# A change to a kernel

A Trainium2 kernel in raw Bass. Each change is traced through the code before it is run; then its result is given, and at the end why.

## The inputs

From the reference program:

~~~python
D_MODEL = 1024
BATCH = 1
SEQ = 512
DEPTH = 1
DEC_BATCH = 8
DEC_SEQ = 8
PAST_LEN = 4096
PAGE_SIZE = 128
CONV_CH = D_MODEL // 2
CONV_WIDTH = 31
N_HEADS = 8
HEAD_DIM = (D_MODEL // 2) // N_HEADS
ATT_W = N_HEADS * HEAD_DIM
N_IDX_HEADS = 8
IDX_DIM = 64
IDX_TOPK_MAX = 256
Q_BLOCK = 128
N_GROUPS = 4
EXPERTS_PER_GROUP = 8
N_EXPERTS = N_GROUPS * EXPERTS_PER_GROUP
TOP_K_IN_GROUP = 2
D_EXPERT = D_MODEL // 4
PLE_DIM = 256
LN_EPS = 1e-5
DEEPNORM_ALPHA = (2.0 * DEPTH) ** 0.25
DEEPNORM_BETA = (8.0 * DEPTH) ** -0.25
IDX_SCALE = (N_IDX_HEADS * IDX_DIM) ** -0.5
IN_SIZES = (CONV_CH, CONV_CH, ATT_W, ATT_W, ATT_W, N_IDX_HEADS * IDX_DIM, IDX_DIM, N_IDX_HEADS, D_MODEL, D_MODEL)
IN_COLS = sum(IN_SIZES)
IN_SPLITS = tuple(int(c) for c in np.cumsum(IN_SIZES)[:-1])
kernel_name = 'hybrid_conv_dsa_hmoe_deepnorm_step'
~~~

The reference program's inputs, by name, type and shape:

~~~text
x_prompt: float32 [1, 512, 1024]
x_sample: float32 [8, 8, 1024]
cache_k: float32 [1, 320, 128, 8, 64]
cache_v: float32 [1, 320, 128, 8, 64]
cache_kidx: float32 [1, 320, 128, 64]
state_conv: float32 [1, 8, 30, 512]
page_table: int32 [8, 32]
p_prompt: float32 [1, 1, 512, 256]
p_sample: float32 [1, 8, 8, 256]
ln0_g: float32 [1024]
ln0_b: float32 [1024]
w_in: float32 [1, 1024, 5192]
b_gate: float32 [1, 2048]
conv_w: float32 [1, 31, 512]
conv_b: float32 [1, 512]
lnc_g: float32 [1, 512]
lnc_b: float32 [1, 512]
w_conv_out: float32 [1, 512, 1024]
w_attn_out: float32 [1, 512, 1024]
w_o: float32 [1, 1024, 1024]
ln1_g: float32 [1, 1024]
ln1_b: float32 [1, 1024]
w_rg: float32 [1, 1024, 4]
b_rg: float32 [1, 4]
w_re: float32 [1, 1024, 32]
b_re: float32 [1, 32]
w_eg: float32 [1, 32, 1024, 256]
w_eu: float32 [1, 32, 1024, 256]
w_ed: float32 [1, 32, 256, 1024]
w_pg: float32 [1, 1024, 1024]
w_pp: float32 [1, 256, 1024]
ln2_g: float32 [1, 1024]
ln2_b: float32 [1, 1024]
~~~

## The kernel

This version passes the check below. Parts that the changes do not touch are left out, as marked.

~~~python
from contextlib import ExitStack
import numpy as np
import concourse.bass as bass
from concourse import mybir
F32 = mybir.dt.float32
I32 = mybir.dt.int32
U32 = mybir.dt.uint32
ALU = mybir.AluOpType
ACT = mybir.ActivationFunctionType
AX = mybir.AxisListType
P = 128
D = 1024
KC = D // P
NP = 512
NB, NQ = 8, 8
NS = NB * NQ
N = NP + NS
# ... lines 18 to 20 left out
NT = len(TILES)
# ... lines 22 to 25 left out
PAGES, PG, NPOOL = 32, 128, 320
# ... lines 27 to 31 left out
NG, EG, NE, F = 4, 8, 32, 256
FC = F // P
PLE = 256
# ... lines 35 to 46 left out
GW = 256
WSLOTS = 3
RING = 4
TR = 4
# ... lines 51 to 57 stand in the diff
XEARLY = 3
YR = 4
def visit_blocks():
    lengths = [len(range(j, NVISIT, NSLOT)) for j in range(NSLOT)]
    return [sum(lengths[:q % NSLOT]) + q // NSLOT for q in range(NVISIT)]
VISITS = visit_blocks()
assert sorted(VISITS) == list(range(NVISIT)) and NVISIT * BLK >= 2 * N + NE * (BLK - 1)
def constants():
    i = np.arange(P)
    par, h, q = i // 64, (i // 8) % 8, i % 8
    rb, rq = (i // 8) % 8, i % 8
# ... lines 69 to 86 left out
    c["visit"] = np.broadcast_to(np.array(VISITS)[None, :], (P, NVISIT))
    c["pagecol"] = np.broadcast_to(np.arange(PAGES)[None, :], (P, PAGES))
    at, col, parts = 0, {}, []
# ... lines 90 to 145 left out
def merged(lead, rng):
    streams = {"sample": sample_jobs(), "prompt": prompt_jobs(), "branch": branch_jobs()}
    jobs, vector_order, ring, slots = [], [], [], []
# ... lines 149 to 252 left out
        elif kind in SCALAR:
# ... lines 254 to 265 left out
        elif kind in ("cv", "croot", "cn"):
            settle(lambda j: j[0] == "conv")
            vector(({"cv": "cstat", "croot": "cnorm", "cn": "csilu"}[kind], a[0]), done)
        elif kind in ("cbP", "cbS", "abP", "abT"):
            vector(job, done)
        elif kind in ("QK", "PT", "PV"):
# ... lines 272 to 277 left out
    while any(streams.values()):
        half = bool(jobs) and jobs[-1][0] == "qk" and jobs[-1][1] % 2 == 0
# ... lines 280 to 377 left out
assert LAST_USE == sorted(LAST_USE)
# ... lines 379 to 391 left out
CHUNKS = [(0, 80), (80, 160), (160, 224), (224, TOPS)]
# ... lines 393 to 401 left out
    PRODUCTS[_j] = range(_n, _n + _take)
    _n += _take
    _due -= _take
# ... lines 405 to 411 stand in the diff
    n = WSLOTS
    for k in range((NGR - BY_VECTOR) * GQ):
        g, j = divmod(k, GQ)
        at = place[("KQ", BY_VECTOR + g - 1, j)] if g else place[("QK", BY_VECTOR - 1)]
        while place[RINGED[LAST_USE[n - WSLOTS]]] < at:
# ... lines 417 to 423 left out
def program(nc, I, O, S):
    ctx = ExitStack()
    with ctx:
        KB = 256
        arena = ctx.enter_context(nc.sbuf_tensor("arena", [P, 207 * KB + 128], F32))
        top = [0]
        def view(at, shape):
            n = int(np.prod(shape))
            ap = arena[:, at:at + n]
            if len(shape) == 2:
                ap = ap.rearrange("p (a b) -> p a b", b=shape[1])
            elif len(shape) == 3:
                ap = ap.rearrange("p (a b c) -> p a b c", b=shape[1], c=shape[2])
            elif len(shape) == 4:
                ap = ap.rearrange("p (a b c d) -> p a b c d", b=shape[1], c=shape[2], d=shape[3])
            return ap
        def take(*shape):
            at = top[0]
            top[0] += (int(np.prod(shape)) + 7) // 8 * 8
            assert top[0] <= 207 * KB + 128, (shape, top[0] / KB)
            return view(at, shape)
        def sem(name):
            return ctx.enter_context(nc.semaphore(name))
# ... lines 447 to 455 left out
        ht_at = top[0]
        hT = take(KC, N)
        wring = take(WSLOTS, KC, GW)
        x_at = top[0]
        mixT = take(KC, N)
# ... lines 461 to 464 left out
        ki_at = top[0]
        kiT = [take(4, PAGES, PG // 2), view(ki_at - 4 * PAGES * PG // 2, (4, PAGES, PG // 2))]
        assert ki_at - 4 * PAGES * PG // 2 >= x_at + 2 * P * HD // KXP
        q_at = top[0]
# ... lines 469 to 478 left out
        assert 9 * D + GW <= 2 * CC * N + NT * H * HD + CC * NP + NP
# ... lines 480 to 498 left out
        pti = take(PAGES).bitcast(I32)
        pgi = take(2).bitcast(I32)
        kxi = take(2, KXP).bitcast(I32)
# ... lines 502 to 509 left out
        half_offs = take(2, 2, NS).bitcast(I32)
        b_end = top[0] = top[0] + 448
        tbuf_at = top[0]
        tbuf = take(TR, 512)
        kx = [view(at + i * P * HD // KXP, (P * HD // KXP,)) for at in (x_at, tbuf_at, work_at) for i in range(2)]
# ... lines 515 to 518 left out
        knew = view(b_end - CC * NS, (CC, NS))
# ... lines 520 to 522 left out
        pbias = [None] + [view(x_at + KC * N + at, (w,)) for at, w in ((0, 2 * P), (2 * P, 3 * P), (5 * P, 4 * P))]
# ... lines 524 to 526 left out
        unit_rows = view(ki_at, (2 * GQ, 2 * H * HD))
        hres = view(ki_at, (NT, D))
        acc = view(ki_at, (2, CLEN + PRE))
        prod = view(ki_at + 2 * (CLEN + PRE), (3, CLEN + PRE))
        hot_at = ki_at + 5 * (CLEN + PRE)
        assert hot_at + PAGES * 80 <= q_at
# ... lines 533 to 540 stand in the diff
        def region(at, end):
            at = [at]
            def get(*shape):
                a = at[0]
                at[0] += int(np.prod(shape))
# ... lines 546 to 559 stand in the diff
        def up_weights(e):
            return e[:, 0:2 * KC * F].rearrange("p (k h c) -> p k h c", k=KC, h=2)
# ... lines 562 to 571 stand in the diff
        hid = rk_(2, P)
        hidT = rk_(2, P)
        cmp_ = view(ki_at + NT * D, (NVISIT, NE))
# ... lines 575 to 585 stand in the diff
        rr = [rc(NT) for _ in range(12)]
# ... lines 587 to 610 stand in the diff
                return tbuf[0:rows, half // 2, half % 2 * GW:half % 2 * GW + width]
            return tbuf[0:rows, TNUM[job] % TR, 0:width]
# ... lines 613 to 618 stand in the diff
        norm_step = sem("norm_step")
        h_ready = sem("h_ready")
        var_ready = sem("var_ready")
        root_ready = sem("root_ready")
        h_out = [sem("h_out0"), sem("h_out1")]
        w_in_ = [sem(f"w_in{i}") for i in range(WSLOTS)]
# ... lines 625 to 634 left out
        taken = sem("taken")
# ... lines 636 to 679 left out
        wr_in = sem("wr_in")
        router_ready = sem("router_ready")
        rexp_done = sem("rexp_done")
        member_ready = sem("member_ready")
# ... lines 684 to 689 stand in the diff
        xt_drained = sem("xt_drained")
        u_full = sem("u_full")
        s_done = sem("s_done")
        a_done = sem("a_done")
        hid_ready = sem("hid_ready")
        y_full = sem("y_full")
        ht_full = sem("ht_full")
        ht_drained = sem("ht_drained")
        y_act = sem("y_act")
        y_out = [sem(f"y_out{i}") for i in range(YR)]
        ln2_in = sem("ln2_in")
# ... lines 701 to 703 left out
        y_ready = sem("y_ready")
# ... lines 705 to 712 left out
        def _(sp):
            sp.dma_start(pgi, I["pt_cols"]).then_inc(pages_in, 16)
            sp.dma_start(xt[0:NS, 0, :], I["x_sample"]).then_inc(x_in[0], 16)
            sp.dma_start(cst[:, 0:P], I["const"][:, 0:P]).then_inc(ident_in, 16)
            sp.dma_start(lng, I["ln0_g"].rearrange("(a d) -> a d", a=1).to_broadcast([P, D])).then_inc(norm_in, 16)
            sp.dma_start(lnb, I["ln0_b"].rearrange("(a d) -> a d", a=1).to_broadcast([P, D])).then_inc(norm_in, 16)
            def load_x(i):
                t = LN_ORDER[i]
                at, rows = TILES[t]
                src = I["x_prompt"][at:at + rows, :] if t < PT else I["x_sample"]
                sp.dma_start(xt[0:rows, i % 2, :], src).then_inc(x_in[i % 2], 16)
            def load_w(n):
                if n >= WSLOTS:
                    sp.wait_ge(full, LAST_USE[n - WSLOTS] + 1)
                at, cols = WGROUPS[n][:2]
                if len(WGROUPS[n]) == 4:
                    src = I["w_in"].rearrange("(p k) c -> p k c", k=KC)
                elif WGROUPS[n][4] == "w_pg":
                    src = I["w_pg"].rearrange("(p k) c -> p k c", k=KC)
                else:
# ... lines 733 to 744 stand in the diff
                sp.dma_start(S["h"][at:at + rows, :], ht[0:rows, i, :]).then_inc(h_out[i % 2], 16)
                if i + 2 < NT:
                    load_x(i + 2)
            sp.dma_start(O["conv_s"][:, 0:PRE - NQ, :], I["state"].rearrange("(b r) c -> b r c", b=NB)[:, NQ:, :]).then_inc(stdone, 16)
            def load_queries(k):
# ... lines 750 to 755 left out
                sp.dma_start(qb[:, k % GQ, :], S["q"][n:n + 1, :].to_broadcast([P, H * HD])).then_inc(qb_in[k % GQ], 16)
            for n in range(WSLOTS, len(WGROUPS)):
                for k in QUERIES_BEFORE[n]:
                    load_queries(k)
                if WGROUPS[n][2] == ("wo", 0, 0):
                    sp.wait_ge(full, after("cbS", 3, 1))
                    sp.dma_start(ptok, I["p_prompt"].rearrange("(t p) c -> p t c", p=P)).then_inc(p_in, 16)
                    sp.dma_start(ptoks[0:NS], I["p_sample"]).then_inc(p_in, 16)
                if WGROUPS[n][2] == ("wo", 1, 0):
                    sp.wait_ge(pv_done, NGR)
                    sp.dma_start(wo3, I["w_o"].rearrange("(k p) c -> p k c", p=P)[:, :, 3 * GW:]).then_inc(wo3_in, 16)
# ... lines 767 to 770 left out
                if WGROUPS[n][2] == ("pg", 0, 0):
                    sp.wait_ge(taken, TAKEN_AT[("abP", 3, 1)])
                    sp.wait_ge(st_out, 32 * NT)
                    sp.dma_start(lng1, I["ln1_g"].rearrange("(a d) -> a d", a=1).to_broadcast([P, D])).then_inc(ln_in, 16)
                    sp.dma_start(lnb1, I["ln1_b"].rearrange("(a d) -> a d", a=1).to_broadcast([P, D])).then_inc(ln_in, 16)
                    sp.dma_start(wr, I["w_r"].rearrange("(p k) c -> p k c", k=KC)).then_inc(wr_in, 16)
                    sp.dma_start(br, I["b_r"].rearrange("(a d) -> a d", a=1).to_broadcast([P, NG + NE])).then_inc(wr_in, 16)
                    sp.dma_start(pairid, I["pairid"]).then_inc(wr_in, 16)
# ... lines 779 to 781 left out
                    for m in range(n, n + WSLOTS):
                        load_w(m)
                    for t in range(PT - 1, NT):
                        at, rows = TILES[t]
# ... lines 786 to 799 stand in the diff
            for t in range(NT):
                load_y(t)
            for t in range(NT):
                at, rows = TILES[t]
                sp.wait_ge(y_ready, t + 1)
# ... lines 805 to 813 left out
        def _(pl):
            nc.gpsimd.memset(bias, 0.0).then_inc(vpad_ready, 1)
            nc.gpsimd.memset(qz, 0.0).then_inc(qz_clear, 1)
            pl.wait_ge(pages_in, 16)
            src = I["cache_kidx"].rearrange("a (j r) d -> (a j) (r d)", j=KXP)
            for i in range(2):
                for j in range(KXP):
                    m = i * KXP + j
                    if i == 0:
                        nc.gpsimd.tensor_scalar(kxi[:, :, j], pgi, KXP, j, ALU.mult, ALU.add).then_inc(kxi_ready, 1)
                        pl.wait_ge(kxi_ready, j + 1)
                    if m >= KXS:
                        o = m - KXS
                        pl.wait_ge(full, after("kxT", o // KXP, o % KXP, 1))
                    pl.indirect_dma_start(kx[m % KXS], None, src,
                                          bass.IndirectOffsetOnAxis(ap=kxi[:, i, j:j + 1], axis=0)
                                          ).then_inc(kx_in[m % KXS], 16)
            pl.wait_ge(full, after("sc", 1, 3, 3))
            nc.gpsimd.memset(gluP[:, :, 0:PRE], 0.0).then_inc(glu_ready, 1)
            pl.wait_ge(glu_ready, 1)
            def gated(c):
                pl.wait_ge(drained, after("aS", c // 2, c % 2))
# ... lines 836 to 839 left out
                pl.wait_ge(glu_ready, 1 + 3 * c + 2)
                nc.gpsimd.tensor_copy(gluS[:, c, :, PRE:], gs[:, c, :].rearrange("p (b q) -> p b q", b=NB)).then_inc(glu_ready, 1)
            def physical_rows(i):
                c0, c1 = CHUNKS[i]
                w = c1 - c0
                hot = view(hot_at, (PAGES, w))
                pl.wait_ge(page_ready, i + 1)
                n = 5 * i
                nc.gpsimd.tensor_tensor(hot, hot, ptf.unsqueeze(2).to_broadcast([P, PAGES, w]), ALU.mult).then_inc(hot_step, 1)
                half = PAGES // 2
                for j in range(4):
                    pl.wait_ge(hot_step, n + 1 + j)
                    nc.gpsimd.tensor_tensor(hot[:, 0:half], hot[:, 0:half], hot[:, half:2 * half], ALU.add).then_inc(hot_step, 1)
                    half //= 2
                pl.wait_ge(hot_step, n + 5)
                nc.gpsimd.tensor_tensor(lst[:, 2, c0:c1], hot[:, 0], hot[:, 1], ALU.add).then_inc(row_ready, 1)
            def conv(c):
                a = acc[:, c % 2]
                for w in range(1, CW):
# ... lines 859 to 863 left out
                    pl.wait_ge(prod_ready, c * CW + w + 1)
                    if w > 1:
                        pl.wait_ge(conv_add, k)
# ... lines 867 to 881 left out
            pl.wait_ge(conv_ready, PCONV)
            pl.wait_ge(conv_add, PCONV * (CW - 1))
            pl.wait_ge(drained, after("offs"))
            def gather_half(g, j, half, landed):
                n = g * GQ + j
                for t in range(2):
                    pl.indirect_dma_start(unit_rows[:, 2 * j + t, half * H * HD:(half + 1) * H * HD], None,
                                          I["cache_kv"].rearrange("n (h d) -> (n h) d", h=2),
                                          bass.IndirectOffsetOnAxis(ap=half_offs[:, half, t, n:n + 1], axis=0)
                                          ).then_inc(landed[j], 16)
            for g in range(NGR):
                if 0 < g <= BY_VECTOR:
                    pl.wait_ge(lg_full, g)
                for j in range(GQ):
                    if g > BY_VECTOR:
                        pl.wait_ge(kq_mul, (g - 1 - BY_VECTOR) * GQ + j + 1)
                    gather_half(g, j, 0, k_in)
                if g:
                    pl.wait_ge(pv_done, g)
                for j in range(GQ):
                    gather_half(g, j, 1, v_in)
# ... lines 903 to 908 stand in the diff
            def gather(p):
                if p >= XR:
                    pl.wait_ge(xt_full, p - XR + 1)
                pl.indirect_dma_start(xg[:, p % XR, :], None, S["x1"].rearrange("n (h d) -> (n h) d", h=2),
                                      bass.IndirectOffsetOnAxis(ap=glist[:, p:p + 1], axis=0),
                                      bounds_check=2 * N - 1, oob_is_err=False).then_inc(xg_in[p % XR], 16)
# ... lines 915 to 921 stand in the diff
            nc.gpsimd.memset(xg[:, 0:XEARLY], 0.0).then_inc(xg_clear, 1)
            pl.wait_ge(xg_clear, 1)
            pl.wait_ge(table_ready, 1)
            for q in range(3):
                load_expert(q)
            pl.wait_ge(glist_ready, 1)
            pl.wait_ge(x1_out, 16 * NT)
            for p in range(XEARLY):
                gather(p)
            pl.wait_ge(full, after("pp", 3, NT - 1))
            for q in range(3, NSLOT):
                load_expert(q)
            pl.wait_ge(taken, TAKEN_AT[("pp", 3, NT - 1)])
            nc.gpsimd.memset(xg[:, XEARLY:], 0.0).then_inc(xg_clear, 1)
            pl.wait_ge(xg_clear, 2)
            for p in range(XEARLY, XR):
                gather(p)
            for p in range(NBLK):
                if p and p + XR - 1 < NBLK:
                    gather(p + XR - 1)
                for q in range(2 * p + NSLOT, 2 * p + NSLOT + 2):
                    if q < NVISIT:
                        load_expert(q)
                scatter(p)
        @block.tensor
        def _(pe):
# ... lines 948 to 952 left out
            def group(job):
                if job in GROUP_AT:
                    n = GROUP_AT[job]
                    pe.wait_ge(w_in_[n % WSLOTS], 16 * (n // WSLOTS + 1))
                if job[0] in WKINDS and job[:2] != ("wo", 3):
                    group.slot = group_of(job) % WSLOTS
            def weights(c0, c1):
                return wring[:, group.slot, :, c0:c1]
            def feature_rows(out, w, a, b):
                for k in range(KC):
                    mm = nc.tensor.matmul(out, w[:, k], hT[:, k, a:b], start=(k == 0), stop=(k == KC - 1))
                return mm
            def token_rows(out, w, t):
                at, rows = TILES[t]
                for k in range(KC):
                    mm = nc.tensor.matmul(out, hT[:, k, at:at + rows], w[:, k], start=(k == 0), stop=(k == KC - 1))
                return mm
            def paired_rows(out, src, pair):
                for k in range(KC):
                    for half in range(2):
                        mm = nc.tensor.matmul(out[NS * half:NS * half + NS, 0:GW], src[:, k, NP:N], pair[half][:, k],
                                              start=(k == 0), stop=(k == KC - 1))
                return mm
            def slot_of(kind, g):
                return wring[:, GROUP_OF[(kind, g)] % WSLOTS, :, 0:GW]
            pairs = []
            def head_sums(c, b):
                pe.wait_ge(drained, after("sc", 1, c, b))
# ... lines 981 to 1058 left out
            for job in JOBS:
# ... lines 1060 to 1224 left out
                elif kind == "qiS":
                    pe.wait_ge(drained, after("hT", PT, 1))
                    pe.wait_ge(w_in_[GROUP_OF[("qi", 1)] % WSLOTS], 16)
# ... lines 1228 to 1255 left out
                elif kind == "sc":
                    i, c, b = a
                    if job == ("sc", 0, 0, 0):
                        pe.wait_ge(drained, after("kxT", 1, KXP - 1, 1))
# ... lines 1260 to 1316 left out
            def up_half(p, part):
                if part == 0:
# ... lines 1319 to 1321 left out
                    for q in (2 * p, 2 * p + 1):
                        pe.wait_ge(expert_in[q % NSLOT], 16 * (q // NSLOT + 1))
# ... lines 1324 to 1339 left out
            def down(p):
                w = [down_weights(eset[q % NSLOT]) for q in (2 * p, 2 * p + 1)]
                pe.wait_ge(ht_drained, p + 1)
                if p >= 2:
                    pe.wait_ge(y_act, p - 1)
# ... lines 1345 to 1350 left out
                mm.then_inc(y_full, 1)
# ... lines 1352 to 1365 left out
            def residual(t):
                rows = TILES[t][1]
                if t == NT - 1:
                    pe.wait_ge(y_ready, 1)
# ... lines 1370 to 1382 left out
            pe.wait_ge(ht_drained, NBLK)
            pe.wait_ge(y_act, NBLK)
# ... lines 1385 to 1391 left out
        def _(act):
            act.dma_start(vec_rows[0:34, 0, :], I["cvec"]).then_inc(vec_in, 16)
            act.dma_start(vec_rows[0:16, 1, 0:P], I["b_gate"].rearrange("(r c) -> r c", c=P)).then_inc(vec_in, 16)
# ... lines 1395 to 1451 left out
            for job in JOBS:
# ... lines 1453 to 1617 left out
                elif kind == "rank":
                    ins = nc.scalar.activation(ranks, ps[:, 0:(NT + 1) * NE], cp)
# ... lines 1620 to 1628 left out
                if kind == "rt" and a[0] == NT - 1:
                    for n_ in range(2):
                        act.wait_ge(router_ready, n_ + 2)
                        v = r1[:, :, 0:NG] if n_ == 0 else r2[:, :, 0:EG]
# ... lines 1633 to 1642 left out
                if kind == "vec":
                    for s in range(2):
                        act.dma_start(ktok[0:120, s, :], I["state"][120 * s:120 * s + 120, :]).then_inc(vec_in, 16)
# ... lines 1646 to 1668 left out
                if p:
                    act.wait_ge(a_done, p)
                nc.scalar.activation(sig, PS[2 + p % 2][:, 0:P], ACT.Sigmoid).then_inc(s_done, 1)
            def rows_act(p):
# ... lines 1673 to 1679 stand in the diff
                if p:
                    rows_act(p - 1)
            rows_act(NBLK - 1)
            for t in range(NT):
# ... lines 1684 to 1687 left out
        def _(dve):
# ... lines 1689 to 1693 left out
            def entry_norm(t):
                rows = TILES[LN_ORDER[t]][1]
                x, h = xt[0:rows, t % 2, :], ht[0:rows, t, :]
                dve.wait_ge(x_in[t % 2], 16 * (t // 2 + 1))
                nc.vector.bn_stats(st[0:rows, 0, :], x[:, 0:512])
                step(nc.vector.bn_stats(st[0:rows, 1, :], x[:, 512:1024]))
                step(nc.vector.bn_aggr(mv[0:rows, 0:2], st[0:rows]))
                nc.vector.tensor_scalar(mv[0:rows, 2:3], mv[0:rows, 1:2], EPS, None, ALU.add).then_inc(var_ready, 1)
                dve.wait_ge(root_ready, t + 1)
                step(nc.vector.reciprocal(mv[0:rows, 2:3], mv[0:rows, 3:4]))
                step(nc.vector.tensor_scalar(h, x, mv[0:rows, 0:1], mv[0:rows, 2:3], ALU.subtract, ALU.mult))
                if t == 0:
                    dve.wait_ge(norm_in, 32)
                step(nc.vector.tensor_tensor(h, h, lng[0:rows], ALU.mult))
# ... lines 1708 to 1727 stand in the diff
                dve.wait_ge(summed, 4 * c + 4)
                step(nc.vector.tensor_scalar(work[:, c * 512:(c + 1) * 512], PS[4 + c][:, :], ISC, None, ALU.mult))
# ... lines 1730 to 1735 stand in the diff
                step(V.max(m, work))
                V.max_index(idxu[:, r * 8:r * 8 + 8], m, work)
                step(V.match_replace(work, m, work, TAKEN))
                for c0, c1 in CHUNKS:
                    if c1 == r * 8 + 8:
                        sub = idxu[:, c0:c1]
                        V.tensor_scalar(L[5].bitcast(U32)[:, c0:c1], sub, 63, None, ALU.bitwise_and)
                        step(V.tensor_scalar(L[4].bitcast(U32)[:, c0:c1], sub, 6, None, ALU.logical_shift_right))
                        step(V.tensor_copy(page[:, c0:c1], L[4].bitcast(U32)[:, c0:c1]))
                        n = CHUNKS.index((c0, c1))
                        if n:
                            dve.wait_ge(row_ready, n)
                        V.tensor_tensor(view(hot_at, (PAGES, c1 - c0)), page[:, c0:c1].unsqueeze(1).to_broadcast([P, PAGES, c1 - c0]),
                                        C["pagecol"].unsqueeze(2).to_broadcast([P, PAGES, c1 - c0]), ALU.is_equal).then_inc(page_ready, 1)
                        V.tensor_scalar(key[:, c0:c1], sub, 2.0, C["par"], ALU.mult, ALU.add)
                        step(V.tensor_scalar(L[6][:, c0:c1], L[5].bitcast(U32)[:, c0:c1], 2.0, C["par"], ALU.mult, ALU.add))
# ... lines 1752 to 1755 left out
            c0, c1 = L[3][0:NS], L[7][0:NS]
            V.tensor_tensor(c0, v0, v1, ALU.is_equal)
            step(V.tensor_tensor(c1, k0, k1, ALU.is_lt))
            step(V.tensor_tensor(c0, c0, c1, ALU.mult))
            step(V.tensor_tensor(c1, v0, v1, ALU.is_gt))
            step(V.tensor_tensor(c0, c0, c1, ALU.add))
# ... lines 1762 to 1765 left out
            step(V.tensor_tensor(reven, reven, c0, ALU.mult))
            V.tensor_tensor(rodd, reven, rodd, ALU.add).then_inc(lists_ready, 1)
            step(V.tensor_tensor(k0, k0, k1, ALU.subtract))
            step(V.tensor_tensor(k0, k0, c0, ALU.mult))
# ... lines 1770 to 1772 left out
            step(V.tensor_tensor(newsel[0:NS], k0.unsqueeze(1).to_broadcast([NS, NQ, TOPS]),
                                 C["newkey"][0:NS].unsqueeze(2).to_broadcast([NS, NQ, TOPS]), ALU.is_equal))
            step(V.tensor_reduce(sm[0:NS, 0:NQ], newsel[0:NS], AX.X, ALU.add))
            own = bias[0:NS, TOPS:KEYS]
            step(V.tensor_tensor(own.rearrange("p (b q) -> p b q", b=NB), C["bsel"][0:NS].unsqueeze(2).to_broadcast([NS, NB, NQ]),
                                 sm[0:NS, 0:NQ].unsqueeze(1).to_broadcast([NS, NB, NQ]), ALU.mult))
# ... lines 1779 to 1794 left out
            V.tensor_copy(kts[:, :, :, TOPS:], kT[:, :, NP:N].unsqueeze(1).to_broadcast([P, GQ, CC, NS])).then_inc(ps_clear, 1)
# ... lines 1796 to 1824 left out
            def head_score(t, h):
# ... lines 1826 to 1830 left out
                sc = pbias[t]
                tb = slot(("pi", t, h), w)
                if h == 0:
                    V.tensor_scalar(sc, tb, wi, None, ALU.mult).then_inc(taken, 1)
                else:
                    V.scalar_tensor_tensor(sc, tb, wi, sc, ALU.mult, ALU.add).then_inc(taken, 1)
                dve.wait_ge(taken, TAKEN_AT[("pi", t, h)])
            def select_round(t, r):
                w = (t + 1) * P
                sc = pbias[t]
# ... lines 1841 to 1876 left out
            for job in VJOBS:
# ... lines 1878 to 1884 left out
                elif kind == "bias":
                    sc = pbias[a[0]]
# ... lines 1887 to 1930 left out
                elif kind == "om":
# ... lines 1932 to 1935 left out
                    V.scalar_tensor_tensor(om.rearrange("p (h d) -> p h d", h=H), PS[6].rearrange("p (h d) -> p h d", h=H),
                                           sm[:, 11:12], C["own"].unsqueeze(2).to_broadcast([P, H, HD]), ALU.mult, ALU.mult).then_inc(om_ready, 1)
# ... lines 1938 to 1943 left out
            for t in range(NT):
                rows = TILES[t][1]
                x = hres[0:rows, t, :]
                for i, g in enumerate(WO_ORDER):
# ... lines 1948 to 1952 left out
                    else:
                        V.scalar_tensor_tensor(r, r, ALPHA, beside[0:rows, i // 2, :], ALU.mult, ALU.add).then_inc(taken, 1)
# ... lines 1955 to 1958 left out
                V.tensor_tensor(x, x, lnb1[0:rows], ALU.add).then_inc(x1_ready, 1)
# ... lines 1960 to 1977 left out
            V.tensor_tensor(r1[:, :, 0:NG], gl, spread(gmax, NG), ALU.subtract).then_inc(router_ready, 1)
# ... lines 1979 to 1991 left out
            V.tensor_reduce(gsum, r1[:, :, 0:NG], AX.X, ALU.add)
# ... lines 1993 to 2009 left out
            V.tensor_tensor(member[:, 0], along(NE), spread(i1, NE), ALU.is_equal)
            step(V.tensor_tensor(member[:, 1], along(NE), spread(i2, NE), ALU.is_equal))
            V.tensor_tensor(member[:, 2], member[:, 0], member[:, 1], ALU.add).then_inc(member_ready, 1)
            def kept(g, t):
                if t < PT:
                    return (ptok if g % 2 else pgk)[:, t, :]
                return beside[0:NS, PAIRED.index(("pgS", g // 2)) % 2, :] if g % 2 else pgk[0:NS, PT, :]
# ... lines 2017 to 2033 left out
            def blocks_and_slots():
                dve.wait_ge(drained, after("rank"))
                cnt = ranks[:, NT * NE:]
                nb, incl, base, whole = [blocks[:, i, :] for i in range(4)]
                whole = whole.bitcast(I32)
                step(V.tensor_scalar(whole, cnt, float(BLK - 1), None, ALU.add))
# ... lines 2040 to 2046 stand in the diff
                now, last = turns[:, NSLOT:], turns[:, 0:NVISIT]
                step(V.tensor_reduce(now, cmp_, AX.X, ALU.add))
                step(V.tensor_tensor(again, now, last, ALU.is_equal))
                step(V.scalar_tensor_tensor(again, again, float(NE), now, ALU.mult, ALU.add))
                V.tensor_scalar(widx, again, float(P), C["part"], ALU.mult, ALU.add).then_inc(table_ready, 1)
                rk = ranks[:, 0:NT * NE].rearrange("p (t e) -> p t e", t=NT)
                step(V.scalar_tensor_tensor(rk, base.unsqueeze(1).to_broadcast([P, NT, NE]), float(BLK), rk, ALU.mult, ALU.add))
                for j in range(2):
                    step(V.tensor_tensor(member[:, j], member[:, j], rk, ALU.mult))
                    step(V.tensor_reduce(rr[j], member[:, j], AX.X, ALU.add))
                    step(V.tensor_copy(slots[:, j, :], rr[j]))
                flat = slots.rearrange("p j t -> p (j t)").bitcast(U32)
                V.tensor_scalar(half_of[:, 0].rearrange("p j t -> p (j t)"), flat, 5, None, ALU.logical_shift_right)
                step(V.tensor_scalar(half_of[:, 1].rearrange("p j t -> p (j t)"), flat, BLK - 1, None, ALU.bitwise_and))
                V.tensor_copy(pidf, pairid.rearrange("p j t -> p (j t)"))
                step(V.tensor_copy(halff, half_of.rearrange("p a j t -> p a (j t)")))
                V.tensor_tensor(in_block, C["visit"].unsqueeze(1).to_broadcast([P, 2 * NT, NVISIT]),
                                halff[:, 0].unsqueeze(2).to_broadcast([P, 2 * NT, NVISIT]), ALU.is_equal)
                V.tensor_scalar(pidf, pidf, float(-2 * N), None, ALU.add)
                step(V.tensor_tensor(in_place, C["iota"][:, 0:BLK].unsqueeze(1).to_broadcast([P, 2 * NT, BLK]),
                                     halff[:, 1].unsqueeze(2).to_broadcast([P, 2 * NT, BLK]), ALU.is_equal))
                V.tensor_tensor(in_place, in_place, pidf.unsqueeze(2).to_broadcast([P, 2 * NT, BLK]), ALU.mult).then_inc(pairs_ready, 1)
            def token_lists():
                dve.wait_ge(plist_full, 1)
                step(V.tensor_scalar(slist, PS[4][:, 0:NBLK], float(2 * N), None, ALU.add))
                step(V.tensor_scalar(glist, slist, 1, None, ALU.logical_shift_right))
                V.tensor_copy(plist, slist)
                step(V.tensor_copy(prows, glist))
                V.tensor_scalar(slist, plist, 2.0, C["par"], ALU.mult, ALU.add)
                V.tensor_scalar(glist, prows, 2.0, C["par"], ALU.mult, ALU.add).then_inc(glist_ready, 1)
# ... lines 2077 to 2098 left out
            def ht_dve(p):
                dve.wait_ge(ht_full, p + 1)
                if p >= 2:
                    dve.wait_ge(y_full, p - 1)
                V.tensor_copy(hidT[:, p % 2, :], PS[4][:, 0:P]).then_inc(ht_drained, 1)
            xt_dve(0)
            for p in range(NBLK):
                if p:
                    ht_dve(p - 1)
                if p + 1 < NBLK:
# ... lines 2109 to 2114 left out
            ht_dve(NBLK - 1)
            dve.wait_ge(ln2_in, 32)
            def sum_moments(t):
# ... lines 2118 to 2120 left out
                for half in range(2):
                    ins = V.bn_stats(st[0:rows, half, :], PS[(2 * t + half) % 8][0:rows, :])
# ... lines 2123 to 2125 left out
            def finish(t):
                rows = TILES[t][1]
                m = um[0:rows, t % 4]
                x = hres[0:rows, t, :]
                dve.wait_ge(deviation_ready, t + 1)
# ... lines 2131 to 2140 stand in the diff
                    finish(t - 1)
            finish(NT - 1)
def kernel(**inputs):
    import concourse.bacc as bacc
# ... lines 2145 to 2148 left out
    arrays = {
        "const": CONST,
        "x_prompt": g["x_prompt"][0], "x_sample": g["x_sample"].reshape(NS, D),
        "cache_kv": np.concatenate([g["cache_k"][0].reshape(NPOOL * PG, H * HD), g["cache_v"][0].reshape(NPOOL * PG, H * HD)], 1),
        "cache_kidx": g["cache_kidx"][0], "state": g["state_conv"][0].reshape(NB * PRE, 512),
        "pt_rows": np.tile(np.repeat(pt, NQ, 0), (2, 1)), "pt_cols": pt.reshape(2, P).T,
# ... lines 2155 to 2157 left out
    up = np.stack([g["w_eg"][0].reshape(NE, KC, P, 2, P), g["w_eu"][0].reshape(NE, KC, P, 2, P)], 4)
    up = up.transpose(0, 2, 1, 3, 4, 5).reshape(NE * P, 2 * KC * F)
    arrays["w_ex"] = np.concatenate([up, g["w_ed"][0].reshape(NE, FC, P, D).transpose(0, 2, 1, 3).reshape(NE * P, KC * F)], 1)
# ... lines 2161 to 2163 left out
    arrays["p_sample"] = g["p_sample"][0].reshape(NS, PLE)
    tok = np.arange(NT * P).reshape(NT, P).T
    arrays["pairid"] = np.stack([2 * tok, 2 * tok + 1], 1).astype(np.int32)
    for k in ("ln2_g", "ln2_b", "w_pg", "w_pp", "ln1_g", "ln1_b", "w_conv_out", "w_attn_out", "w_o"):
        arrays[k] = g[k][0]
    arrays = {k: np.ascontiguousarray(v) for k, v in arrays.items()}
    I = {k: nc.dram_tensor("in_" + k, v.shape, mybir.dt.from_np(v.dtype), kind="ExternalInput").ap() for k, v in arrays.items()}
    outs = {"k_p": [NP, 512], "v_p": [NP, 512], "kidx_p": [NP, 64], "k_s": [NS, 512], "v_s": [NS, 512], "kidx_s": [NS, 64],
            "conv_p": [PRE, 512], "conv_s": [NB, PRE, 512],
            "y_p": [NP, D], "y_s": [NS, D]}
    O = {k: nc.dram_tensor("out_" + k, s, F32, kind="ExternalOutput").ap() for k, s in outs.items()}
    S = {"x1": nc.dram_tensor("scr_x1", [N, D], F32, kind="Internal").ap(),
         "ypair": nc.dram_tensor("scr_ypair", [2 * N, D], F32, kind="Internal").ap(),
         "h": nc.dram_tensor("scr_h", [N, D], F32, kind="Internal").ap(),
         "q": nc.dram_tensor("scr_q", [NS, H * HD], F32, kind="Internal").ap()}
    program(nc, I, O, S)
    r = run(nc, [{"in_" + k: v for k, v in arrays.items()}], core_ids=[0]).results[0]
    r = {k: r["out_" + k] for k in outs}
    return (r["y_p"].reshape(1, NP, D), r["y_s"].reshape(NB, NQ, D),
# ... lines 2183 to 2186 left out
~~~

## The check

Each version is built for the chip and then run in the instruction-level simulator with its race detector on. The run must end, and the outputs must be finite and agree with the reference within bounds. A version can fail by a data race, a semaphore race, a deadlock, NaN or inf, wrong values, a read of memory that it has not written, or a refusal by the build. The simulator fills memory that was never written with NaN and refuses most reads of bytes that still belong to an earlier tile.

## Change 1, to the kernel above

~~~diff
--- before.py
+++ after.py
@@ -51,7 +51,7 @@
 KXS = 6
 KXP = 8
 BLK = 32
-NSLOT = 5
+NSLOT = 6
 NBLK = -(-(2 * N + NE * (BLK - 1)) // BLK // 2)
 NVISIT = 2 * NBLK
 XR = 5
@@ -405,7 +405,7 @@
 assert _n == PCONV * CW
 GROUP_AT = {g[2]: n for n, g in enumerate(WGROUPS)}
 PG0 = GROUP_AT[("pg", 0, 0)]
-ROOT_BEFORE = {("kxT", 0, 0, 0): 0, ("kxT", 0, 7, 0): 1, ("kxT", 1, 2, 0): 2, ("kxT", 1, 5, 0): 3, ("sc", 0, 0, 0): 4}
+ROOT_BEFORE = {("kxT", 0, 0, 0): 0, ("sc", 0, 0, 0): 1, ("sc", 0, 0, 2): 2, ("sc", 0, 1, 0): 3, ("sc", 0, 1, 2): 4}
 def query_loads():
     before = {n: [] for n in range(len(WGROUPS))}
     place = {j: i for i, j in enumerate(JOBS)}
@@ -533,8 +533,9 @@
         gaT = view(q_at, (KC, N))
         assert q_at + 2 * CC * N <= q_at + KC * N
         oT = view(q_at + 2 * CC * N + NT * H * HD, (CC, N))
-        lng1 = view(q_at, (D,))
-        lnb1 = view(q_at + D, (D,))
+        lng_at = q_at + 2 * 3 * KC * F
+        lng1 = view(lng_at, (D,))
+        lnb1 = view(lng_at + D, (D,))
         ctok = view(x_at + KC * N + 9 * P, (2, 512))
         brow = view(x_at + KC * N + 9 * P + 1024, (2, GW))
         csig = view(x_at + KC * N + 9 * P + 1024, (2, CC, P))
@@ -546,14 +547,15 @@
                 assert at[0] <= end, (shape, at[0], end)
                 return view(a, shape)
             return get
-        rb = region(q_at + 2 * D, b_end)
         rk_ = region(ki_at + NT * D, q_at)
         ESIZE = 3 * KC * F
         w_at = x_at - WSLOTS * KC * GW
         assert ht_at + KC * N == w_at and ht_at + 2 * ESIZE >= x_at
-        eset = [rb(ESIZE), rb(ESIZE)] + [view(ht_at + i * ESIZE, (ESIZE,)) for i in (2, 0, 1)]
+        late_at = lng_at + ESIZE
+        eset = [view(at, (ESIZE,)) for at in (q_at, q_at + ESIZE, ht_at + 2 * ESIZE, ht_at, ht_at + ESIZE, lng_at)]
         xg_at = ht_at + 3 * ESIZE
         assert xg_at + XR * 512 <= ki_at
+        rd = region(late_at, b_end)
         wo3 = view(ki_at + NT * D, (KC, GW))
         def wide_slot(i):
             return wring[:, i].rearrange("p k c -> p (k c)").rearrange("p (k c) -> p k c", k=CC)
@@ -562,10 +564,14 @@
         def down_weights(e):
             return e[:, 2 * KC * F:].rearrange("p (c d) -> p c d", c=FC)
         xg = view(xg_at, (XR, 512))
-        ys_at = q_at + 2 * D + 6 * KC * F
-        rb(3, D)
-        ys = view(ys_at, (YR, 512))
-        rc = region(ys_at, ys_at + 3 * D)
+        rc = region(lng_at + 2 * D, late_at)
+        widx = rd(NVISIT).bitcast(I32)
+        slist = rd(NBLK).bitcast(I32)
+        glist = rd(NBLK).bitcast(I32)
+        ys_at = late_at + NVISIT + 2 * NBLK
+        rd(2, 512)
+        ys = [view(at, (512,)) for at in (ys_at, ys_at + 512, tbuf_at + NT * 2 * P, ki_at + NT * D + 18 * P)]
+        lng2, lnb2 = [view(ht_at + 2 * ESIZE + i * D, (D,)) for i in range(2)]
         xT = rk_(3, 4, P)
         sig = rk_(P)
         act_ = rk_(P)
@@ -575,11 +581,11 @@
         assert NVISIT * NE <= 3 * 4 * P + 6 * P
         in_block = xT.rearrange("p a b c -> p (a b c)")[:, 0:2 * NT * NVISIT].rearrange("p (n b) -> p n b", b=NVISIT)
         in_place = xT.rearrange("p a b c -> p (a b c)")[:, 2 * NT * NVISIT:2 * NT * (NVISIT + BLK)].rearrange("p (n i) -> p n i", i=BLK)
-        pT = rb(PLE // P, N)
+        pT = rc(PLE // P, N)
         ptok = view(xg_at + XEARLY * 512, (NT - 1, PLE))
         ptoks = view(xg_at, (PLE,))
-        wr = rb(KC, NG + NE)
-        br = rb(NG + NE)
+        wr = view(ys_at, (KC, NG + NE))
+        br = view(ys_at + KC * (NG + NE), (NG + NE,))
         rl = rc(NT, NG + NE)
         r1 = rc(NT, NG + NE)
         r2 = rc(NT, NG + NE)
@@ -587,24 +593,20 @@
         member = C["qrow"][:, 0:3 * NT * NE].rearrange("p (a t e) -> p a t e", a=3, t=NT)
         ranks = rc((NT + 1) * NE)
         blocks = rc(4, NE)
-        turns = rb(NSLOT + NVISIT)
-        again = rb(NVISIT)
-        widx = rb(NVISIT).bitcast(I32)
-        slots = rb(2, NT).bitcast(I32)
-        pairid = rb(2, NT).bitcast(I32)
-        plist = rb(NBLK)
-        prows = rb(NBLK)
-        slist = rb(NBLK).bitcast(I32)
-        glist = rb(NBLK).bitcast(I32)
-        beside = rb(2, GW)
+        turns = rd(NSLOT + NVISIT)
+        again = rd(NVISIT)
+        slots = rd(2, NT).bitcast(I32)
+        pairid = rd(2, NT).bitcast(I32)
+        plist = rd(NBLK)
+        prows = rd(NBLK)
+        beside = rc(2, GW)
         half_of = rc(2, 2, NT).bitcast(U32)
         halff = rc(2, 2 * NT)
         pidf = rc(2 * NT)
         pgk = rc(NT, GW)
-        ytok = view(x_at, (NT, 2, D))
-        assert x_at + NT * 2 * D <= ki_at
+        ytok = view(ht_at, (NT, 2, D))
+        assert NT * 2 * D <= 2 * ESIZE
         spot = view(tbuf_at, (NT, 2, P))
-        assert 6 * D <= 3 * KC * F + 3 * D
         def handed(job, width, rows):
             if job in LATE:
                 half = LATE[job] % (2 * TR)
@@ -613,6 +615,7 @@
         PS = [ctx.enter_context(nc.psum_tensor(f"ps{i}", [P, 512], F32)) for i in range(8)]
         ident_in = sem("ident_in")
         const_in = sem("const_in")
+        table_in = sem("table_in")
         norm_in = sem("norm_in")
         vec_in = sem("vec_in")
         x_in = [sem("x_in0"), sem("x_in1")]
@@ -684,6 +687,7 @@
         table_ready = sem("table_ready")
         glist_ready = sem("glist_ready")
         xg_clear = sem("xg_clear")
+        first_in = sem("first_in")
         expert_in = [sem(f"expert_in{i}") for i in range(NSLOT)]
         xg_in = [sem(f"xg_in{i}") for i in range(XR)]
         xt_full = sem("xt_full")
@@ -733,12 +737,12 @@
                     src = I[WGROUPS[n][4]].rearrange("(k p) c -> p k c", p=P)
                 slot = wide_slot(n % WSLOTS) if cols > GW else wring[:, n % WSLOTS, 0:src.shape[1], 0:cols]
                 sp.dma_start(slot, src[:, :, at:at + cols]).then_inc(w_in_[n % WSLOTS], 16)
-            load_w(0)
-            load_w(1)
+            for n in range(WSLOTS):
+                load_w(n)
             sp.dma_start(cst[:, P:], I["const"][:, P:]).then_inc(const_in, 16)
-            load_w(2)
+            sp.wait_ge(w_in_[WSLOTS - 1], 16)
             load_x(1)
-            sp.dma_start(pti, I["pt_rows"]).then_inc(const_in, 16)
+            sp.dma_start(pti, I["pt_rows"]).then_inc(table_in, 16)
             for i, t in enumerate(LN_ORDER):
                 at, rows = TILES[t]
                 sp.wait_ge(h_ready, i + 1)
@@ -786,14 +790,16 @@
                         sp.wait_ge(x1_ready, t + 1)
                         sp.dma_start(S["x1"][at:at + rows, :], hres[0:rows, t, :]).then_inc(x1_out, 16)
                     sp.wait_ge(full, after("woS", 1))
-                    sp.dma_start(lng1, I["ln2_g"].rearrange("(a d) -> a d", a=1).to_broadcast([P, D])).then_inc(ln2_in, 16)
-                    sp.dma_start(lnb1, I["ln2_b"].rearrange("(a d) -> a d", a=1).to_broadcast([P, D])).then_inc(ln2_in, 16)
+                    sp.dma_start(eset[0], I["w_ex"][0:P, :]).then_inc(first_in, 16)
                 if not PG0 <= n < PG0 + WSLOTS:
                     load_w(n)
             def load_y(t):
                 at, rows = TILES[t]
                 sp.dma_start(ytok[0:rows, t].rearrange("p j d -> p (j d)"),
                              S["ypair"].rearrange("(n j) d -> n (j d)", j=2)[at:at + rows, :]).then_inc(yt_in[t], 16)
+            sp.wait_ge(y_full, (NVISIT - NSLOT) // 2 + 1)
+            sp.dma_start(lng2, I["ln2_g"].rearrange("(a d) -> a d", a=1).to_broadcast([P, D])).then_inc(ln2_in, 16)
+            sp.dma_start(lnb2, I["ln2_b"].rearrange("(a d) -> a d", a=1).to_broadcast([P, D])).then_inc(ln2_in, 16)
             sp.wait_ge(y_full, NBLK)
             for i in range(YR):
                 sp.wait_ge(y_out[i], 16 * ((NBLK - i + YR - 1) // YR))
@@ -903,6 +909,8 @@
             def load_expert(q):
                 if q >= NSLOT:
                     pl.wait_ge(y_full, (q - NSLOT) // 2 + 1)
+                elif q == 0:
+                    pl.wait_ge(first_in, 16)
                 pl.indirect_dma_start(eset[q % NSLOT], None, I["w_ex"],
                                       bass.IndirectOffsetOnAxis(ap=widx[:, q:q + 1], axis=0),
                                       bounds_check=NE * P - 1, oob_is_err=False).then_inc(expert_in[q % NSLOT], 16)
@@ -915,7 +923,7 @@
             def scatter(p):
                 pl.wait_ge(y_act, p + 1)
                 pl.indirect_dma_start(S["ypair"].rearrange("n (h d) -> (n h) d", h=2),
-                                      bass.IndirectOffsetOnAxis(ap=slist[:, p:p + 1], axis=0), ys[:, p % YR, :], None,
+                                      bass.IndirectOffsetOnAxis(ap=slist[:, p:p + 1], axis=0), ys[p % YR], None,
                                       bounds_check=4 * N - 1, oob_is_err=False).then_inc(y_out[p % YR], 16)
             pl.wait_ge(wr_in, 48)
             pl.wait_ge(full, after("pT", NT - 1))
@@ -1673,7 +1681,7 @@
                 act.wait_ge(y_full, p + 1)
                 if p >= YR:
                     act.wait_ge(y_out[p % YR], 16 * (p // YR))
-                nc.scalar.activation(ys[:, p % YR, :], PS[5 + p % 2][:, :], cp).then_inc(y_act, 1)
+                nc.scalar.activation(ys[p % YR], PS[5 + p % 2][:, :], cp).then_inc(y_act, 1)
             act.wait_ge(glist_ready, 1)
             for p in range(NBLK):
                 sigmoid_act(p)
@@ -1708,20 +1716,18 @@
                 nc.vector.tensor_tensor(h, h, lnb[0:rows], ALU.add).then_inc(h_ready, 1)
             entry_norm(0)
             dve.wait_ge(ident_in, 16)
-            dve.wait_ge(const_in, 32)
+            dve.wait_ge(const_in, 16)
             dve.wait_ge(drained, after("kw", PT))
             nc.vector.tensor_tensor(zsel[0:NS, :].rearrange("p (a h q) -> p a h q", a=2, h=H),
                                     C["qsel"][0:NS, :].rearrange("p (a h q) -> p a h q", a=2, h=H),
                                     kw[0:NS, NT - 1, 64:72].unsqueeze(1).unsqueeze(3).to_broadcast([NS, 2, H, NQ]),
                                     ALU.mult).then_inc(z_ready, 1)
-            entry_norm(1)
             dve.wait_ge(drained, after("wcol"))
             for b in range(NB):
                 nc.vector.tensor_scalar(w2[:, b, :], C["w2mask"][:, b * 32:(b + 1) * 32], wcol[:, b:b + 1], None,
                                         ALU.mult).then_inc(w2_ready, 1)
-            entry_norm(2)
-            entry_norm(3)
-            entry_norm(4)
+            for i in range(1, NT):
+                entry_norm(i)
             dve.wait_ge(drained, after("scnew"))
             step(nc.vector.tensor_tensor(work[:, HALF:], scn, C["newmask"], ALU.add))
             for c in range(4):
@@ -1730,6 +1736,7 @@
             L = [lst[:, i, :] for i in range(8)]
             V = nc.vector
             page, key, row = L[0], L[1], L[2]
+            dve.wait_ge(table_in, 16)
             step(V.tensor_copy(ptf, pti))
             for r in range(TOPS // 8):
                 m = vals[:, r * 8:r * 8 + 8]
@@ -2040,7 +2047,8 @@
                 step(V.tensor_scalar(whole, whole, 5, None, ALU.logical_shift_right))
                 step(V.tensor_copy(nb, whole))
                 step(V.tensor_tensor_scan(incl, C["ones"][:, 0:NE], nb, 0.0, ALU.mult, ALU.add))
-                V.memset(turns[:, 0:NSLOT], -1.0)
+                V.memset(turns[:, 0:1], 0.0)
+                V.memset(turns[:, 1:NSLOT], -1.0)
                 V.tensor_tensor(base, incl, nb, ALU.subtract)
                 step(V.tensor_tensor(cmp_, C["visit"].unsqueeze(2).to_broadcast([P, NVISIT, NE]),
                                      incl.unsqueeze(1).to_broadcast([P, NVISIT, NE]), ALU.is_ge))
@@ -2131,10 +2139,10 @@
                 V.reciprocal(m[:, 2:3], m[:, 3:4])
                 for half in range(2):
                     c0, c1 = half * 512, half * 512 + 512
-                    ins = V.scalar_tensor_tensor(x[:, c0:c1], PS[(2 * t + half) % 8][0:rows, :], m[:, 0:1], lng1[0:rows, c0:c1],
+                    ins = V.scalar_tensor_tensor(x[:, c0:c1], PS[(2 * t + half) % 8][0:rows, :], m[:, 0:1], lng2[0:rows, c0:c1],
                                                  ALU.subtract, ALU.mult)
                 step(ins)
-                V.scalar_tensor_tensor(x, x, m[:, 2:3], lnb1[0:rows], ALU.mult, ALU.add).then_inc(y_ready, 1)
+                V.scalar_tensor_tensor(x, x, m[:, 2:3], lnb2[0:rows], ALU.mult, ALU.add).then_inc(y_ready, 1)
             for t in range(NT):
                 sum_moments(t)
                 if t:
~~~

### Trace

1. Hunks in order.
- `NSLOT` goes 5 to 6; `expert_in`, `VISITS`, `turns` and the waits on `y_full` follow.
- `ROOT_BEFORE` moves the ACT square roots of entry norms 1 to 4 to later places, all at `sc` jobs.
- `lng1`/`lnb1` move to `lng_at`; `eset` becomes six buffers, the sixth at `lng_at`.
- `rc` becomes the region from `lng_at + 2 * D` to `late_at`; `rd` is the region from there to `b_end`.
- `ys` becomes four separate views; `lng2`/`lnb2` are new.
- `pT` and `beside` move from `rb` to `rc`; `wr`/`br` overlay `ys_at`; `ytok` moves to `ht_at`.
- Semaphores `table_in` and `first_in` are added.
- SP reorders its first loads, preloads `eset[0]`, and loads the ln2 vectors late.
- Pool waits for `first_in`; scatter and ACT use `ys[p % YR]`.
- DVE moves `entry_norm(1)` after `w2`, waits for `table_in`, and seeds `turns[:, 0:1]` with 0.

2. Constants. N = 576. NBLK: -2144 // 32 = -67, // 2 = -34, so 34; NVISIT = 68. Six slots give lengths 12, 12, 11, 11, 11, 11, which sum to 68. `VISITS` stays a permutation. ESIZE = 3 * 8 * 256 = 6144.

3. Layout relative to `q_at`. `eset[0]` is 0..6144 and `eset[1]` is 6144..12288. `lng1` is 12288..13312 and `lnb1` ends at 14336. `rc` is 14336..18432, and `rd` starts at 18432. `eset[5]` is 12288..18432, so it covers `lng1`, `lnb1` and all of `rc`.

4. Does `rc` fit? `pT` 1152, `rl`, `r1`, `r2` 540, `rr` 60, `ranks` 192, `blocks` 128, `beside` 512, `half_of` 20, `halff` 20, `pidf` 10, `pgk` 1280: 3914 of 4096. It fits. `rd` ends at 18432 + 136 + 1024 + 74 + 68 + 20 + 68 = 19822; the old `rb` ended at 19761. `b_end` depends on takes left out, so the 61 extra words cannot be checked.

5. Is the seeded `turns` sound? SP copies `I["w_ex"][0:P, :]`, expert 0, into `eset[0]`. Visit 0 then compares `now` with 0. If equal, the index is at least 32 * 128, above the bounds check, and nothing is fetched; otherwise it is fetched. `elif q == 0: pl.wait_ge(first_in, 16)` orders the fetch behind the preload, and the PE's wait on `expert_in[0]` comes through that. Both outcomes leave the right weights.

6. What did the preload overwrite? `gaT` is 0..4608, and the staging up to 7168 seems to lie behind `wait_ge(st_out, 32 * NT)`; `oT` starts at 7168. The wait for `TAKEN_AT[("abP", 3, 1)]` precedes it. No conflict is visible. The earlier tenant of 12288..14336 is left out.

7. `lng2`/`lnb2` lie in `eset[2]`. SP waits for `y_full` (68 - 6) // 2 + 1 = 32, so blocks 0..31 are done. Slot 2 is visited at q = 2, 8, ..., 62, and 62 belongs to block 31. Its last reader is finished.

8. `ytok` takes 10240 words from `ht_at`, below 2 * 6144, in slots 3 and 4. It loads after `wait_ge(y_full, NBLK)`. Ordered.

9. `ys`. Views 0 and 1 overlay `wr`/`br` (324 words), read by the router long before p = 0. View 2 is `tbuf` words 1280..1792, past `spot` at 0..1280. View 3 starts after 18 * P: `xT` 12P, `sig` P, `act_` P, `hid` 2P, `hidT` 2P. Its end is `ki_at` + 5120 + 2304 + 512 = 7936, below the 8192 words of `kiT`. Reuse waits on `y_out[p % YR]`. Clean.

10. Entry norms. DVE now does `w2` before `entry_norm(1)`. The root for norm 1 runs before `("sc", 0, 0, 0)`, which itself follows `w2`; `wcol` comes from the sample rows, norm 0. No cycle appears in the printed lines, though the placement of the prompt `hT` jobs is left out. `table_in` 16 precedes the copy of `pti`, and `const_in` now has one increment of 16, which the DVE wait matches.

11. Who still reads `rc` when `eset[5]` is loaded? `for q in range(3, NSLOT): load_expert(q)` formerly ran q = 3, 4, to `ht_at` and `ht_at + ESIZE`, the home of `hT` and the weight ring, which only the PE reads; `pl.wait_ge(full, after("pp", 3, NT - 1))` covered that. Now q = 5 runs there too. In `load_expert(5)`, q < NSLOT and q is not 0, so there is no further wait. It writes 12288..18432 on 128 partitions.

12. The router values, `ranks`, `half_of` and `pidf` are finished: Pool has waited for `glist_ready`, and DVE issues them in order. `pT` is read by the PE's `pp` matmuls, covered by `full`. `lng1`/`lnb1` are read before `x1_ready`, covered by `x1_out`.

13. That leaves `pgk` and `beside`. `kept(g, t)` gives `ptok` or `pgk` for prompt tiles and, for odd g on the sample tile, `beside[0:NS, ...]`. For ("pp", 3, 4) that is `beside`, at words 16408..16920 (14336 + 2072), inside `eset[5]`. When is it read? The `pg` gates are kept there and combined with the `pp` product. The body that calls `kept` is left out, but Pool's own next wait shows the last reader: `pl.wait_ge(taken, TAKEN_AT[("pp", 3, NT - 1)])` guards the memset of `xg[:, XEARLY:]`, which overlays `ptok`, the sibling store that `kept` returns.

14. Does `full` imply `taken`? `full` counts the PE's end of the matmul; `taken` is incremented by DVE when it has consumed the product, hence afterwards. At `full` for ("pp", 3, 4), the DVE reading of `beside` for that job has not been ordered before anything on Pool. The Trainium skill's overview says engines run in parallel and meet only through semaphores. The `taken` wait stands after the loop that issues `load_expert(5)`, so it arrives too late.

15. Can the fetch be harmless by its slot's seed? `turns[:, 1:NSLOT]` is -1, so q = 5 never compares equal and all 128 rows are fetched. Waiting on the PE alone leaves the DMA write and the DVE read of `beside` unordered. Earlier `pgk` reads may be in the same position.

16. Weighing. The write of `eset[5]` against the DVE reads of `beside` holds on every schedule as a missing order; wrong values would only be its consequence, and the race detector would report it first. The unseen `b_end` margin and the `hT` placement are lesser risks. The forecast is a data race on SBUF at the sixth expert load.

Verdict before the run: it fails with a data race (chance of passing: 12 in 100).

### Result

The version failed with a data race.

~~~text
RaceCondition: Single-core race (core 0)
WRITE(arena) without proper synchronization with prior op READ(arena) which is DVE instruction #1016, but this WRITE is only synchronized with DVE instructions through #1014. The current op is SDMA packets on SWDGE queue 0 (qPoolDynamic) engines 0,1,2,3,4,5,6,7,8,9,10,11,12,13,14,15 (#280 on engine 0).
Prior Instruction I-11322 : DVE TensorScalarPtr wait:S[norm_step]>=436 out=[dt.float32@arena_set+23368:[[53120, 128], [1, 256]]] in=[dt.float32@arena_set+23368:[[53120, 128], [1, 256]], 1.189207115002721, dt.float32@arena_set+48018:[[53120, 128], [1, 256]]] op0=AluOpType.mult reverse0=False op1=AluOpType.add reverse1=False apply_transpose=False is_tensor_scalar_addr=False is_scalar_tensor_tensor=True is_tensor_tensor_scan=False negate_second_output=False  update:S[taken]++1
Current Instruction I-1458 :  PL DMACopy out=[dt.float32@arena_set+43336:[[53120, 128], [1, 6144]]] in=[dt.float32@in_w_ex_set:[[6144, 4096], [1, 6144]], dt.int32@arena_set+49485:[[53120, 128], [1, 1]], R[Pool_val_4095_1456]] queue=qPoolDynamic mode=Copy oob_is_err=False cce_op=AluOpType.bypass single_packet=False ant_dge_precooked=False  update:S[expert_in5]+=16
~~~

## Trying a fix

Steps 14 and 15 found it. `expert_in5` marks the write at 43336, which is `lng_at`, under Pool's wait on `full` alone. Counting `rc` from 45384 puts 48018 at `pgk[:, 0]`, not `beside`, read by the DVE instruction that increments `taken`. Only slot 5 must wait for `taken`.

~~~diff
--- before.py
+++ after.py
@@ -938,7 +938,8 @@
                 gather(p)
             pl.wait_ge(full, after("pp", 3, NT - 1))
-            for q in range(3, NSLOT):
+            for q in range(3, NSLOT - 1):
                 load_expert(q)
             pl.wait_ge(taken, TAKEN_AT[("pp", 3, NT - 1)])
+            load_expert(NSLOT - 1)
             nc.gpsimd.memset(xg[:, XEARLY:], 0.0).then_inc(xg_clear, 1)
             pl.wait_ge(xg_clear, 2)
~~~

The last `taken` count follows the DVE reads of both `pgk` and `beside`, so the sixth load comes after them. No count changes, and block 2 is the first to need `expert_in[5]`, so no cycle arises. One risk remains: visit 57 may be empty, its fetch skipped by the bounds check, and the PE would then read old bytes of `eset[5]`, some perhaps never written. Later overlays could also hide a fault. A pass is the likelier outcome. Chance of passing: 77 in 100.

The patched version passed the check.

The pass confirms that moving the sixth load behind `taken` removes the race and that nothing hidden fails the check; the patched version was not run on a chip. It cures the fault, giving up the overlap of that load with the last DVE products. "Pool's wait on `full` alone" is too narrow: `glist_ready` and `x1_out` are also waited on, without covering this read. That the `taken` count follows every `pgk` and `beside` read rests partly on left-out lines. The try's "visit 57" should read visit 5, which carries block 57.

## Why change 1 failed

A PE count covers only those DVE reads that the PE had waited for, directly or through another engine: the checker finds the fetch ordered only through DVE #1014, and the reader is #1016. The rule comes from the message and the code. Before the change, slots 3 and 4 overlaid `hT`, the weight ring and the first 1536 words of `mixT`, and `pgk` lay in no expert slot, so the wait on `full` was enough.

On a chip the order is equally missing, since engines meet only through semaphores. Loss is possible (not run), but visit 5 carries block 57 and is dropped if fewer blocks exist.

The trace in hindsight. Steps 11 to 14 decided it: the sixth load stands before the `taken` wait, and `full` does not cover DVE. The reader reported is `pgk` tile 0, which step 13 named as a candidate, then left for `beside` (47456..47968), and which step 15 allows again in its last sentence; a race on `beside` is likely but not run. Step 13's choice rested on the left-out body that calls `kept`.

Step 15 is false where it says "all 128 rows are fetched". Visit 5 is block 12 + 12 + 11 + 11 + 11 = 57; when 57 is not below the block total, `now` is 32 and every index is at least 4096, past the bound 4095. Step 9 is wrong on one view, without effect: the 324 words of `wr` and `br` lie in view 0 alone (512 words), and view 1 does not overlay them. Step 11 is incomplete, also without effect: slot 4 ends at `ht_at` + 12288, while the ring ends at `ht_at` + 10752, so it reaches into `mixT` as well. The totals recount correctly. The first result shows that the `b_end` and `hT` doubts did not stop the build or the run before this point; the patched version's pass settles them for the simulator.

To carry over. When a prefetch buffer is added over memory with other tenants, list every engine that reads or writes those tenants and check that the waits before the first load put it after the last access of each, directly or through a wait of another engine, and not only after the matmul that ends the phase.
